# A change to a kernel

A Trainium2 kernel in raw Bass. Each change is traced through the code before it is run; then its result is given, and at the end why.

## The inputs

From the reference program:

~~~python
D_MODEL = 1024
BATCH = 1
SEQ = 256
DEPTH = 1
D_MIX = D_MODEL
LRU_WIDTH = D_MIX // 4
LRU_BLOCKS = 4
LRU_CONV = 4
LRU_C = 8.0
HG_HEADS = 4
HG_DK = 64
HG_DV = 64
HG_CHUNK = 64
ATT_HEADS = 8
ATT_HD = 64
MOBA_BLOCK = 256
MOBA_TOPK = 3
Q_BLOCK = 64
D_FF = 4 * D_MODEL
EPS = 1e-6
NEG = -1e30
TINY = 1e-30
SPLITS = (LRU_WIDTH, LRU_WIDTH,
          HG_HEADS * HG_DK, HG_HEADS * HG_DK, HG_HEADS * HG_DV, HG_HEADS * HG_DV,
          ATT_HEADS * ATT_HD, ATT_HEADS * ATT_HD, ATT_HEADS * ATT_HD)
D_IN = sum(SPLITS)
D_OUT_CAT = LRU_WIDTH + HG_HEADS * HG_DV + ATT_HEADS * ATT_HD
GLA_HEADS = 4
GLA_DK = 128
GLA_DV = 256
GLA_RANK = 16
GLA_TAU = 16.0
GLA_CHUNK = 64
GLA_QK = GLA_HEADS * GLA_DK
GLA_V = GLA_HEADS * GLA_DV
SGU_GROUPS = 8
SGU_CH = D_MODEL // SGU_GROUPS
SGU_W = SGU_GROUPS * SGU_CH
SGU_CHUNK = 128
PEER_HEADS = 8
PEER_NKEYS = 128
PEER_NEXP = PEER_NKEYS * PEER_NKEYS
PEER_DQ = 256
PEER_TOPK = 16
PEER_BLOCK = 128
IN_WIDTH = sum(IN_SIZES)
def setup_inputs(seed=0):
    out = dict(first_inputs(seed))
    for name, value in second_inputs(seed + 1).items():
        if name != "x":
            out[name + "_2"] = value
    return out
def setup_inputs(seed=0):
    import zlib
    import numpy as np
    out = dict(_drawn_inputs(seed))
    spreads = {}
    factors = {'lru_ba': 8.0,
     'lru_bx': 8.0,
     'hg_norm_w': 4.724,
     'lru_out_norm': 2.936,
     'b_ada_2': 4.011,
     'norm1_w_2': 8.0,
     'b_alpha_2': 8.0,
     'gla_norm_w_2': 8.0,
     'sgu_ln_w_2': 8.0,
     'sgu_ln_b_2': 8.0,
     'sgu_b_2': 8.0,
     'norm2_w_2': 8.0,
     'peer_w_q_2': 8.0,
     'peer_keys1_2': 8.0,
     'peer_keys2_2': 8.0,
     'peer_down_2': 8.0,
     'peer_up_2': 8.0,
     'final_norm_w_2': 2.818}
    for name, (base, spread) in spreads.items():
        noise = np.random.default_rng([zlib.crc32(name.encode()), seed]).standard_normal(out[name].shape)
        drawn = base * np.exp(spread * noise) if base else spread * noise
        out[name] = __import__('jax').numpy.asarray(drawn.astype(out[name].dtype))
    for name, factor in factors.items():
        out[name] = (out[name] * factor).astype(out[name].dtype)
    return out
~~~

## The kernel

This version passes the check below. Parts that the changes do not touch are left out, as marked.

~~~python
import concourse.bass as bass
from concourse import mybir
from concourse.alu_op_type import AluOpType as ALU
from contextlib import ExitStack
import numpy as np
F32 = mybir.dt.float32
F32R = mybir.dt.float32r
U32 = mybir.dt.uint32
BF16 = mybir.dt.bfloat16
ACT = mybir.ActivationFunctionType
AX = mybir.AxisListType
P = 128
D = 1024
T = 256
# ... lines 15 to 18 left out
NEXP_ROWS = 128
R = 4
N_IN_F, N_IN_M, N_WOUT, N_FFN, N_IN2_F, N_IN2_M, N_WOUT2, N_WQ, N_PEER = 8, 8, 8, 32, 8, 48, 8, 16, NEXP_ROWS
# ... lines 22 to 25 left out
T_FFN = T_WOUT + N_WOUT
# ... lines 27 to 30 left out
T_PEER = T_WQ + N_WQ
T_UP = T_PEER + N_PEER
T_END = T_UP + N_PEER
HALF = N_PEER // 2
# ... lines 35 to 43 left out
    before = GROUPS[:GROUPS.index(group)]
# ... lines 45 to 65 left out
    before = GROUPS[:GROUPS.index(group)]
# ... lines 67 to 107 left out
def build(nc, x, stream, ada, cols, rows, lru_w, hgmask, causal, alibi, iota, walr, wup, sguw, keys, out):
    ctx = ExitStack()
    with ctx:
# ... lines 111 to 113 left out
        def S(name):
            if name not in sems:
                sems[name] = ctx.enter_context(nc.semaphore(name))
            return sems[name]
# ... lines 118 to 123 left out
        uh = sb("uh", [P, 2, T], F32R)
        ul = sb("ul", [P, 2, T], F32R)
# ... lines 126 to 130 left out
        arena = sb("arena", [P, 32768])
# ... lines 132 to 140 left out
        def take(n, *dims):
            a = arena[:, top[0]:top[0] + n]
# ... lines 143 to 183 left out
        adar2 = arena[:, shared + 4096:shared + 8192].rearrange("p (r n) -> p r n", r=R)
# ... lines 185 to 208 left out
        eqs = arena[:, 16640:16640 + 8 * 16 * NPAIR].rearrange("p (a b) -> p a b", b=NPAIR)
# ... lines 210 to 224 left out
        units3 = arena[:, :].rearrange("p (n t) -> p n t", t=T)
        fin_t = arena[:, 2048:4096].rearrange("p (a d) -> p a d", a=TT)
        fin_g = arena[:, 4096:5120]
        fin_w = arena[:, 5120:6144]
        fin_o = arena[:, 6144:8192].rearrange("p (a d) -> p a d", a=TT)
        last_sq = arena[:, 8192:10240].rearrange("p (a d) -> p a d", a=TT)
        bank = [ctx.enter_context(nc.psum_tensor(f"bank{i}", [P, 512], F32)) for i in range(8)]
# ... lines 232 to 235 left out
        def c_(name, j=None, n=1):
            a, b = COLS[name]
            return col[:, a:b] if j is None else col[:, a + j:a + j + n]
# ... lines 239 to 250 left out
        def _(sp):
            def tile(slot, row, free):
                if free is not None:
# ... lines 254 to 268 left out
            def ada_tile(n, row=None, free=None):
                if free is None and n >= R:
                    free = n - R + 1
                if free is not None:
                    sp.wait_ge(ada_used, free)
                src = ada[n * P:(n + 1) * P, :] if row is None else ada[bass.ds(row, P), :]
                sp.dma_start((adar if n < ADA_FIRST else adar2)[:, n % R, :], src).then_inc(ada_full[n % R], 16)
# ... lines 276 to 287 left out
            first = T_FFN + 10
            with sp.Fori(0, 6) as i:
                for u in range(R):
                    for n in (first + 2 * u, first + 2 * u + 1):
# ... lines 292 to 295 left out
            for n in range(first + 48, T_IN2_F + 8):
# ... lines 297 to 306 left out
            with sp.Fori(0, (T_WOUT2 + 4 - T_IN2_F - 8) // R) as i:
# ... lines 308 to 332 left out
            with sp.Fori(0, (T_UP + HALF - T_WQ) // R - 1) as i:
                for u in range(R):
                    tile(u, i * (R * P) + (T_WQ + 8 + R + u) * P, i * R + (T_WQ + 8 + u + 1))
            sp.wait_ge(S("weighted"), 2 + N_PEER // 2)
            sp.dma_start(xs[:, :], x_spill).then_inc(S("last_in"), 16)
            sp.wait_ge(S("u_lo"), HALF)
            sp.dma_start(fin_g, g_spill).then_inc(S("last_in"), 16)
            sp.dma_start(fin_w, rows[:, 4 * D:5 * D].to_broadcast([P, D])).then_inc(S("last_in"), 16)
            with sp.Fori(0, (T_END - T_UP - HALF - 8) // R) as i:
                for u in range(R):
                    tile(u, i * (R * P) + (T_UP + HALF + 8 + u) * P, i * R + (T_UP + HALF + 8 - R + u + 1))
# ... lines 344 to 351 left out
        def _(pool):
            def lo(slot, count):
                pool.wait_ge(hi_done, count)
                nc.gpsimd.tensor_tensor(wlo[:, slot, :], raw[:, slot, :], whi[:, slot, :].bitcast(F32),
                                        ALU.subtract).then_inc(lo_done, 1)
            def los(a, b):
                with pool.Fori(0, (b - a) // R) as i:
# ... lines 359 to 363 left out
            def rs(name, tt=None):
                a = 2 * (RS_AT + SS[name])
                return st[:, a:a + 2] if tt is None else st[:, a + tt:a + tt + 1]
# ... lines 367 to 419 left out
        def _(act):
            def hi(slot, group, used):
                act.wait_ge(raw_full[slot], group * 16 + 16)
                if used is not None:
                    act.wait_ge(tile_used, used)
                nc.scalar.activation(whi[:, slot, :], raw[:, slot, :], ACT.Copy).then_inc(hi_done, 1)
            def his(a, b):
                with act.Fori(0, (b - a) // R) as i:
# ... lines 428 to 437 left out
            def sums(src, tt, n, scratch, dst, done):
                nc.scalar.activation(scratch[:, tt, 0:n], src, ACT.Square, accum_out=dst[:, tt:tt + 1])\
# ... lines 440 to 442 left out
            def upper_among(group, gains, banks):
                for b in banks:
                    act.wait_ge(acc_ready, acc_filled(group, b))
                    for j in range(2):
                        k = 2 * b + j
                        last = nc.scalar.activation(xh[:, k, :], bank[T_BANKS[b]][:, j * T:(j + 1) * T], ACT.Copy,
                                                    scale=gains[:, k:k + 1])
                    last.then_inc(S("turned_hi"), 1)
            def upper(group, gains=None, first=0, banks=range(4)):
                for b in banks:
                    act.wait_ge(acc_ready, acc_filled(group, b))
                    if gains is None:
                        last = nc.scalar.activation(xh[:, 2 * b:2 * b + 2, :],
                                                    bank[first + b][:, :].rearrange("p (a t) -> p a t", a=2), ACT.Copy)
                    else:
                        for k, src in halves(b):
                            last = nc.scalar.activation(xh[:, k, :], src, ACT.Copy, scale=gains[:, k:k + 1])
                    last.then_inc(S("turned_hi"), 1)
            def upper_shifted(group, gains, shifts, n_affine, at):
                for pair in range(2):
                    act.wait_ge(acc_ready, acc_filled(group, 2 * pair + 1))
                    for k, src in halves(2 * pair + 1, at):
                        own(nc.scalar.activation(src, src, ACT.Identity, scale=gains[:, k:k + 1], bias=shifts[:, k:k + 1]))
                    act.wait_ge(S("affine"), n_affine + pair + 1)
                    own.sync()
                    for b in (2 * pair, 2 * pair + 1):
                        nc.scalar.activation(xh[:, 2 * b:2 * b + 2, :],
                                             bank[at[b]][:, :].rearrange("p (a t) -> p a t", a=2), ACT.Copy)\
# ... lines 471 to 473 left out
            upper("mix_T", c_("mix"), banks=(0, 1))
            hi(1, 0, None)
            upper("mix_T", c_("mix"), banks=(2, 3))
# ... lines 477 to 487 left out
            nc.scalar.activation(xc, bank[1][:, :].rearrange("p (a b) -> p a b", a=2), ACT.Copy)\
# ... lines 489 to 542 left out
            def head_pT(h):
# ... lines 544 to 546 left out
                nc.scalar.activation(pT[:, h % 2, :], bank[3 if h < 6 else h - 2][:, 0:384], ACT.Copy).then_inc(S("a_pT"), 1)
            def y_upper(b):
                act.wait_ge(acc_ready, acc_filled("y_T", b))
                for j in range(2):
                    k = 2 * b + j
                    last = nc.scalar.activation(xh[:, k, :], bank[Y_BANKS[b]][:, j * T:(j + 1) * T], ACT.Copy,
# ... lines 553 to 600 left out
            def unit(slot, n):
# ... lines 602 to 605 left out
                nc.scalar.activation(uh[:, slot, :], u_, ACT.Square)
                nc.scalar.activation(u_, u_, ACT.Square).then_inc(S("ffn_act"), 1)
            def units(base, count):
                def his_of(i, n0):
                    for n in (base + 3 + n0 * 2, base + 4 + n0 * 2):
                        hi(n % R, i + n // R if i is not None else n // R,
                           i * R + (n + 1 - R) if i is not None else n + 1 - R)
# ... lines 613 to 616 left out
                with act.Fori(0, (count - 2) // 2) as j:
# ... lines 618 to 630 left out
            for tt in range(TT):
                act.wait_ge(S("in2_sq"), 2 * tt + 2)
                act.wait_ge(S("roots"), rooted(f"in2{tt}"))
                nc.scalar.activation(xn[:, tt, 512:1024], bank[2 * tt + 1][:, :], ACT.Copy, scale=rs("n1", tt))\
# ... lines 635 to 638 left out
            def read_out(group, tiles_end, dst, func, sum_to=None):
                for b in range(4):
# ... lines 641 to 644 left out
                    extra = {} if sum_to is None else dict(accum_out=sum_to[:, b:b + 1])
# ... lines 646 to 660 left out
            own.sync()
            nc.scalar.activation(t1, t1, ACT.Ln, bias=1.0).then_inc(S("z_ln"), 1)
            his(T_IN2_M + 16 + 3, T_IN2_M + 24 + 3)
            act.wait_ge(S("g_diff"), 1)
            nc.scalar.activation(t2, t1, ACT.Exp, scale=1.0 / 16)
            nc.scalar.activation(t3, t1, ACT.Exp, scale=-1.0 / 16).then_inc(S("g_dec"), 1)
            act.wait_ge(S("g_diffx"), 1)
            nc.scalar.activation(t1[:, :, 0:P], t1[:, :, 0:P], ACT.Exp, scale=-1.0 / 16)
            nc.scalar.activation(t1[:, :, P:T], tG[:, :, P:T], ACT.Exp, scale=1.0 / 16).then_inc(S("g_dec"), 1)
            his(T_IN2_M + 24 + 3, T_IN2_M + 32 + 3)
            act.wait_ge(S("r_out"), 4)
            nc.scalar.activation(xn, mr, ACT.Sigmoid).then_inc(S("r_sig"), 1)
            his(T_IN2_M + 32 + 3, T_IN2_M + 40 + 3)
            read_out("m_ga", T_IN2_M + 40, mga, ACT.Sigmoid)
            act.wait_ge(S("r_gated"), 1)
            act.wait_ge(S("gla_o"), 1)
            for tt in range(TT):
                for h in range(4):
                    nc.scalar.activation(xn[:, tt, h * T:(h + 1) * T],
                                         bank[4 + 2 * tt + h // 2][:, (h % 2) * T:(h % 2 + 1) * T], ACT.Square,
                                         accum_out=gss[:, 4 * tt + h:4 * tt + h + 1]).then_inc(S("gla_ss"), 1)
            upper_of(T_IN2_M + 40 + 3, T_WOUT2 + 2)
            for b in range(3):
                act.wait_ge(acc_ready, acc_filled("m_gb", b))
                nc.scalar.activation(bank[b][:, :], bank[b][:, :], ACT.Sigmoid).then_inc(S("gb_out"), 1)
            upper_of(T_WOUT2 + 2, T_WOUT2 + 3)
            act.wait_ge(tile_used, T_IN2_M + 48)
            nc.scalar.activation(bank[3][:, :], bank[3][:, :], ACT.Sigmoid).then_inc(S("gb_out"), 1)
            upper("merged_T", first=4)
            upper_of(T_WOUT2 + 3, T_WQ)
            upper_of(T_WQ, T_WQ + 1)
            act.wait_ge(S("x3_done"), 2)
            sums(xres[:, 0, :], 0, D, xn, s_(SS["n2"]), S("squares"))
            upper_of(T_WQ + 1, T_WQ + 2)
            for b in (2, 3):
                act.wait_ge(S("x3_done"), b + 1)
                half = slice((b % 2) * 512, (b % 2 + 1) * 512)
                nc.scalar.activation(xn[:, 1, half], xres[:, 1, half], ACT.Square, accum_out=in2_sq[:, b:b + 1])\
                    .then_inc(S("wq_sq"), 1)
            act.wait_ge(S("wq_sq"), 2)
            act.wait_ge(S("roots"), rooted("wq1"))
            nc.scalar.activation(xn[:, 1, 512:1024], xres[:, 1, 512:1024], ACT.Copy, scale=rs("n2", 1))\
                .then_inc(S("wq_right"), 1)
            act.wait_ge(S("gain_set"), 2)
            upper_shifted("wq_T", gain[:, 8:16], mod[:, 16:24], 2, range(4))
            upper_of(T_WQ + 2, T_WQ + R)
            his(T_WQ + R, T_PEER + R)
            act.wait_ge(S("spilled"), 32)
            def expert_units(c, i):
                k = i * R if i is not None else 0
                if c < HALF:
                    act.wait_ge(tile_used, k + (T_PEER + c + 1))
# ... lines 713 to 719 stand in the diff
            EXP_AT = 44
            with act.Fori(0, EXP_AT // R) as i:
                for u in range(R):
                    expert_units(u, i)
            act.wait_ge(S("top_shift"), 1)
            nc.scalar.activation(tg, tg, ACT.Exp).then_inc(S("top_exp"), 1)
            with act.Fori(0, (HALF - EXP_AT) // R) as i:
# ... lines 727 to 735 stand in the diff
                    act.wait_ge(tile_used, k + (T_UP + c + 1 - R))
                if not (c == 0 and i is None):
                    act.wait_ge(S("u_lo"), k + c)
                src = arena[:, c * T:(c + 1) * T] if i is None else arena[:, bass.ds(i * (R * T) + c * T, T)]
                nc.scalar.activation(xh[:, c % R, :], src, ACT.Copy)
                nc.scalar.activation(bank[5][:, 0:T], src, ACT.Copy).then_inc(S("u_hi"), 1)
# ... lines 742 to 750 stand in the diff
                    expert_upper(R + u, i)
            act.wait_ge(S("weighted"), 2 + N_PEER // 2)
            with act.Fori(0, HALF // R - 1) as i:
                for u in range(R):
                    expert_upper(HALF + u, i)
            for c in range(N_PEER - R, N_PEER):
                expert_upper(c, None, ahead=c + 2 < N_PEER)
            for b in range(4):
                act.wait_ge(S("x4_done"), b + 1)
                at = (b // 2, slice((b % 2) * 512, (b % 2 + 1) * 512))
                nc.scalar.activation(last_sq[:, at[0], at[1]], xres[:, at[0], at[1]], ACT.Square,
                                     accum_out=in2_sq[:, b:b + 1]).then_inc(S("last_sq"), 1)
                if b == 1:
                    act.wait_ge(S("fin_weighted"), 2)
                    act.wait_ge(S("roots"), rooted("last0"))
                    nc.scalar.activation(fin_o[:, 0, :], fin_t[:, 0, :], ACT.Copy, scale=rs("out", 0))\
                        .then_inc(S("out_first"), 1)
            act.wait_ge(S("fin_weighted"), 4)
            act.wait_ge(S("roots"), rooted("last1"))
            nc.scalar.activation(fin_o[:, 1, 512:1024], fin_t[:, 1, 512:1024], ACT.Copy, scale=rs("out", 1))\
                .then_inc(S("out_right"), 1)
        @block.tensor
        def _(pe):
            def f_tile(slot, count, dst, turned=None, ks=range(KC)):
                pe.wait_ge(lo_done, count)
                for k in ks:
                    if turned and k % 2 == 0:
                        pe.wait_ge(S("turned_lo"), turn(turned, 4, k // 2 + 1))
                    h_, l_ = whi[:, slot, k * P:(k + 1) * P], wlo[:, slot, k * P:(k + 1) * P]
                    nc.tensor.matmul(dst, h_, xh[:, k, :], start=(k == 0), stop=False)
                    nc.tensor.matmul(dst, h_, xl[:, k, :], start=False, stop=False)
                    last = nc.tensor.matmul(dst, l_, xh[:, k, :], start=False, stop=(k == KC - 1))
                if KC - 1 in ks:
                    last.then_inc(tile_used, 1)
            def first_two(base, turned, between):
                for ks in (range(KC // 2), range(KC // 2, KC)):
                    for n in (base, base + 1):
                        f_tile_wide(n % R, n + 1, bank[4 + n % 2][:, :], turned, ks)
                        if ks[0] == 0:
                            between(n - base)
            def f_tile_wide(slot, count, dst, turned=None, ks=range(KC)):
                pe.wait_ge(lo_done, count)
                for k in ks:
                    if turned and k % 2 == 0:
                        pe.wait_ge(S("turned_lo"), turn(turned, 4, k // 2 + 1))
                    h_, l_ = whi[:, slot, k * P:(k + 1) * P], wlo[:, slot, k * P:(k + 1) * P]
                    if k < KC - 1:
                        nc.tensor.matmul(dst, h_, xhl[:, :, k, :], start=(k == 0), stop=False)
                        nc.tensor.matmul(dst[:, 0:T], l_, xh[:, k, :], start=False, stop=False)
                    else:
                        nc.tensor.matmul(dst[:, 0:T], l_, xh[:, k, :], start=False, stop=False)
                        nc.tensor.matmul(dst, h_, xhl[:, :, k, :], start=False, stop=True).then_inc(tile_used, 1)
            def m_tile(slot, count, ah, al, group=None, start=False, final=False, banks=range(4),
                       used=True):
                pe.wait_ge(lo_done, count)
                start = start or group is not None
                for b in banks:
                    tt, half = b // 2, b % 2
                    cs = slice(half * 512, (half + 1) * 512)
                    ts = slice(tt * P, (tt + 1) * P)
                    if group is not None:
                        name, n = acc_freed(group, b)
                        pe.wait_ge(S(name), n)
                    nc.tensor.matmul(bank[b][:, :], ah[:, ts], whi[:, slot, cs], start=start, stop=False)
                    nc.tensor.matmul(bank[b][:, :], ah[:, ts], wlo[:, slot, cs], start=False, stop=False)
                    last = nc.tensor.matmul(bank[b][:, :], al[:, ts], whi[:, slot, cs], start=False, stop=final)
                    if used and b == banks[-1]:
                        last.then_inc(tile_used, 1)
                    elif final:
                        last.then_inc(acc_ready, 1)
            def m_group(a, group, turned=None, before=lambda k: None, within={}):
                for k in range(KC):
# ... lines 823 to 825 left out
                    def part(**kw):
                        m_tile((a + k) % R, a + k + 1, xh[:, k, :], xl[:, k, :], group if k == 0 else None,
                               final=(k == KC - 1), **kw)
                    if k in within:
                        part(banks=(0, 1), used=False)
                        within[k]()
                        part(banks=(2, 3))
                    else:
                        part()
            def m_group_by_banks(a, group, late, turned=None, before=lambda k: None, within={}, ahead=lambda b, k: None,
                                 order=range(4)):
                def tile(k, **kw):
                    m_tile((a + k) % R, a + k + 1, xh[:, k, :], xl[:, k, :], final=(k == KC - 1), **kw)
                for k in range(KC - late):
# ... lines 840 to 843 left out
                    if k in within:
                        tile(k, banks=(0, 1), used=False, **kw)
                        within[k]()
                        tile(k, banks=(2, 3), **kw)
                    else:
                        tile(k, **kw)
                for b in order:
                    for k in range(KC - late, KC):
# ... lines 852 to 854 left out
                        tile(k, banks=(b,), used=b == 3)
            def turn_of(group, src, ready, tt, bs):
                for b in bs:
# ... lines 858 to 862 left out
                    for j in range(2):
                        k = 2 * b + j
                        last = nc.tensor.transpose(bank[turn_bank(group, b)][:, j * T + tt * P:j * T + (tt + 1) * P],
                                                   src[:, tt, k * P:(k + 1) * P], ident[:, :])
                    if tt:
                        last.then_inc(acc_ready, 1)
            def transposes(group, name, src, first=0, tts=range(TT)):
                for tt in tts:
                    pe.wait_ge(S("wq_left" if tt else "wq_first"), 1)
                    for b in range(4):
# ... lines 873 to 877 left out
                        for j in range(2):
                            k = 2 * b + j
                            last = nc.tensor.transpose(bank[first + b][:, j * T + tt * P:j * T + (tt + 1) * P],
                                                       src[:, tt, k * P:(k + 1) * P], ident[:, :])
                        if tt:
                            last.then_inc(acc_ready, 1)
            def keep_warm(n, dst):
                for _ in range(n):
                    nc.tensor.matmul(dst, uh[:, 0, 0:P], uh[:, :, :].rearrange("p a t -> p (a t)"), start=True, stop=True)
# ... lines 887 to 912 left out
            def level_scores(n):
# ... lines 914 to 916 left out
                elif n < 6:
                    pe.wait_ge(S("h_acc"), 2 * n)
                elif n == 8:
# ... lines 920 to 1088 left out
            def pairs(base, count, group, name, name_of_turn):
                def m_of(slot, count_, u, ready, **kw):
                    pe.wait_ge(S(name + "_lo"), ready)
                    m_tile(slot, count_, uh[:, u, :], ul[:, u, :], **kw)
                first_two(base, name_of_turn, x1_turn)
                m_of((base + 2) % R, base + 3, 0, 1, group=group)
                with pe.Fori(0, (count - 2) // 2) as j:
# ... lines 1096 to 1194 left out
            with pe.Fori(0, N_WQ // R - 1) as i:
# ... lines 1196 to 1203 left out
                for j in range(4):
                    n = 4 * q + j
                    tt, m = n // 16, n % 16
                    last = nc.tensor.matmul(bank[q % 4][:, j * P:(j + 1) * P], pq[:, m, tt * P:(tt + 1) * P],
                                            ky[:, m % 2, :], start=True, stop=True)
                last.then_inc(S("sc_mm"), 1)
            def expert_f(c, i):
                k = i * R if i is not None else 0
                if i is not None or c >= 2:
                    pe.wait_ge(S("expert_act"), k + (c - 1))
                f_tile(c % R, k + (T_PEER + c + 1), bank[4 + c % 2][:, 0:T])
            def weights8(j, i):
                pe.wait_ge(S("onehot"), (i * 12 if i is not None else 0) + (2 * j + 2))
                pe.wait_ge(S("weighted"), (i * 6 if i is not None else 0) + max(2, j + 1))
                for t_ in range(8):
                    slot = (2 * j + t_ // 4) % 3
                    for part in range(3):
                        last = nc.tensor.matmul(bank[6 + j % 2][:, t_ * HALF:(t_ + 1) * HALF], oneB[slot][:, t_ % 4, :],
                                                oneA[:, slot, part, t_ % 4, :], start=(part == 0), stop=(part == 2))
                last.then_inc(S("weights_made"), 1)
            for c in range(R):
                expert_f(c, None)
            CHOSEN_AT = 56
            with pe.Fori(0, CHOSEN_AT // R - 1) as i:
                for u in range(R):
                    expert_f(R + u, i)
            pe.wait_ge(S("chosen"), 1)
            for j, src in enumerate((t1f, t2f, tg)):
                for tt in range(TT):
                    last = nc.tensor.transpose(bank[6 + j // 2][:, (j % 2) * T + tt * P:(j % 2) * T + (tt + 1) * P],
                                               src[:, 8 * tt:8 * tt + 8, :], ident[:, :])
            last.then_inc(S("chosen_T"), 1)
            with pe.Fori(0, (HALF - CHOSEN_AT) // R) as i:
                for u in range(R):
                    expert_f(CHOSEN_AT + u, i)
            def expert_f_wide(c, i):
                k = i * 12 if i is not None else 0
                pe.wait_ge(S("expert_act"), k + (c - 1))
                f_tile_wide(c % R, k + (T_PEER + c + 1), bank[4 + c % 2][:, :])
            for u in range(4):
                if u % 2 == 0:
                    weights8(u // 2, None)
                expert_f_wide(HALF + u, None)
            with pe.Fori(0, (HALF - 4) // 12) as i:
                for u in range(4, 16):
                    if u % 2 == 0:
                        weights8(u // 2, i)
                    expert_f_wide(HALF + u, i)
            def expert_m(c, i, per=R, **kw):
                k = i * per if i is not None else 0
                pe.wait_ge(S("u_lo"), k + (c + 1))
                m_tile(c % R, k + (T_UP + c + 1), xh[:, c % R, :], xl[:, c % R, :], **kw)
# ... lines 1256 to 1262 stand in the diff
                        weights8((HALF + c) // 2, i)
                    expert_m(c, i, per=12)
            with pe.Fori(0, HALF // R - 1) as i:
                for u in range(R):
                    expert_m(HALF + u, i)
            expert_m(N_PEER - R, None)
            for b in range(4):
                for c in range(N_PEER - R + 1, N_PEER):
                    expert_m(c, None, final=(c == N_PEER - 1), banks=(b,), used=b == 3)
        @block.vector
        def _(v):
            own = Steps(v, S("dve_steps"))
            tst, tsc, ttt, stt = nc.vector.tensor_tensor, nc.vector.tensor_scalar, nc.vector.tensor_tensor, \
                nc.vector.scalar_tensor_tensor
            def rs(name, tt):
                a = 2 * (RS_AT + SS[name]) + tt
                return st[:, a:a + 1]
            def turned(name, gains, first=0, banks=range(4), at=range(8)):
                for b in banks:
                    v.wait_ge(S("turned_hi"), turn(name, 4, b + 1))
                    if gains is None:
                        last = ttt(xl[:, 2 * b:2 * b + 2, :], bank[at[first + b]][:, :].rearrange("p (a t) -> p a t", a=2),
                                   xh[:, 2 * b:2 * b + 2, :].bitcast(F32), ALU.subtract)
                    else:
                        for j in range(2):
                            k = 2 * b + j
                            last = stt(xl[:, k, :], bank[b][:, j * T:(j + 1) * T], gains[:, k:k + 1],
                                       xh[:, k, :].bitcast(F32), ALU.mult, ALU.subtract)
                    last.then_inc(S("turned_lo"), 1)
            def turned_shifted(group, name, gains, shifts, at):
                for b in (0, 2):
                    v.wait_ge(acc_ready, acc_filled(group, b))
                    for j in range(2):
                        k = 2 * b + j
                        src = bank[at[b]][:, j * T:(j + 1) * T]
                        last = tsc(src, src, gains[:, k:k + 1], shifts[:, k:k + 1], ALU.mult, ALU.add)
                    last.then_inc(S("affine"), 1)
                turned(name, None, at=at)
            def turned_among(name, gains, banks):
                for b in banks:
                    v.wait_ge(S("turned_hi"), turn(name, 4, b + 1))
                    for j in range(2):
                        k = 2 * b + j
                        last = stt(xl[:, k, :], bank[T_BANKS[b]][:, j * T:(j + 1) * T], gains[:, k:k + 1],
                                   xh[:, k, :].bitcast(F32), ALU.mult, ALU.subtract)
                    last.then_inc(S("turned_lo"), 1)
            def ada_tile(n):
                g, m = n // 4, n % 4
                acc_ = bank[7 if n < R else 6 if n < ADA_FIRST else 4][:, :]
                w_ = (adar if n < ADA_FIRST else adar2)[:, n % R, :]
                v.wait_ge(ada_full[n % R], 16 * (n // R + 1))
                if n:
# ... lines 1315 to 1317 left out
                for j in range(2):
                    k = 2 * m + j
                    src = w_[:, j * 512:(j + 1) * 512]
                    if k == 0:
                        ins = tsc(acc_, src, sil[:, 0:1], None, ALU.mult)
                    else:
                        ins = stt(ada_sum(g) if k == KC - 1 else acc_, src, sil[:, k:k + 1], acc_, ALU.mult, ALU.add)
# ... lines 1325 to 1345 left out
            def in_f(n):
                v.wait_ge(tile_used, n + 1 if n < N_IN_F else T_IN_QK + n - N_IN_F + 1)
                k = F_ORDER[n]
                d_, src = zF[:, k, :], bank[4 + n % 2][:, 0:T]
                stt(d_, src, 0.125 if k in (8, 9, 10, 11) else 1.0, mix_r, ALU.mult, ALU.mult)\
                    .then_inc(S("in_f"), 1)
            def chunks(a, n, dst, done):
                with v.Fori(0, n // 2) as i:
                    for u in range(2):
                        v.wait_ge(tile_used, i * 2 + (a + u + 1))
                        d_ = dst[:, bass.ds(i * 2 + u, 1), :]
                        src = bank[4 + u][:, :].rearrange("p (a b t) -> p a t b", a=1, b=2)
                        nc.vector.tensor_reduce(d_, src, AX.X, ALU.add).then_inc(done, 1)
# ... lines 1359 to 1373 left out
            def totals(h):
                even_odd = lambda t_: t_.rearrange("p (a two) -> p a two", two=2)
                src, copy_ = even_odd(tot(h)), even_odd(tot_copy(h))
                for dst in (tot(2 * h), tot_copy(2 * h)):
                    own(ttt(dst.unsqueeze(2), src[:, :, 0:1], copy_[:, :, 1:2], ALU.mult))
# ... lines 1379 to 1429 left out
            def level_acc(n):
                for odd in range(2):
# ... lines 1432 to 1434 left out
                    src = bank[4 + odd][:, :].rearrange("p (a b) -> p a b", a=4)
                    dst = att[:, 4 * odd:4 * odd + 4, :]
                    mk = msk[:, min(n, 5):min(n, 5) + 1, :].bitcast(U32).to_broadcast([P, 4, P])
                    if n:
                        nc.vector.copy_predicated(dst, mk, src).then_inc(S("h_acc"), 1)
                    else:
                        ttt(dst, src, ident[:, :].unsqueeze(1).to_broadcast([P, 4, P]), ALU.mult)\
# ... lines 1442 to 1481 left out
            def a_soft(h):
# ... lines 1483 to 1485 left out
                stt(sc[:, h % 2, :], ali, -2.0 ** -(h + 1), bank[2 if h < 6 else h - 2][:, 0:384], ALU.mult, ALU.subtract)\
                    .then_inc(S("a_raw"), 1)
                v.wait_ge(S("a_raw"), h + 1)
                for tt, (a, b) in enumerate(((0, 128), (128, 384))):
                    last = nc.vector.tensor_reduce(nmx[:, 2 * h + tt:2 * h + tt + 1], sc[:, h % 2, a:b], AX.X, ALU.min)
                last.then_inc(S("a_max"), 1)
            def y_lower(b):
                v.wait_ge(S("turned_hi"), turn("y", 4, b + 1))
                for j in range(2):
                    k = 2 * b + j
                    last = stt(xl[:, k, :], bank[Y_BANKS[b]][:, j * T:(j + 1) * T], c_("ygain", k),
                               xh[:, k, :].bitcast(F32), ALU.mult, ALU.subtract)
# ... lines 1498 to 1514 left out
            nc.vector.tensor_reduce(hss, h2.rearrange("p a (h e) -> p (a h) e", h=4), AX.X, ALU.add)\
# ... lines 1516 to 1575 left out
            for i in range(N_FFN):
# ... lines 1577 to 1582 left out
                nc.vector.tensor_reduce(u_, bank[4 + i % 2][:, :].rearrange("p (a t) -> p t a", a=2), AX.X, ALU.add)\
                    .then_inc(S("ffn_sum"), 1)
                v.wait_ge(S("ffn_act"), i + 1)
                ttt(ul[:, i % 2, :], u_, uh[:, i % 2, :].bitcast(F32), ALU.subtract).then_inc(S("ffn_lo"), 1)
# ... lines 1587 to 1629 left out
            def in2_f(n):
                v.wait_ge(tile_used, T_IN2_F + n + 1)
                nc.vector.tensor_reduce(qk[:, n, :], bank[2 + n % 2][:, :].rearrange("p (a t) -> p t a", a=2), AX.X,
# ... lines 1633 to 1676 left out
            own(stt(t2, t2, 0.0, t1, ALU.min, ALU.subtract))
# ... lines 1678 to 1686 left out
            ttt(v8(t1), v8(tG), v8(tG)[:, :, 63:64].to_broadcast([P, 8, P]), ALU.subtract).then_inc(S("g_diff"), 1)
            read_out("m_v", T_IN2_M + 24, mv, "v_out")
            v.wait_ge(S("g_dec"), 1)
            ttt(t1[:, :, 0:P], tG[:, :, 0:P], tG[:, :, P - 1:P].to_broadcast([P, 4, P]), ALU.subtract)\
# ... lines 1691 to 1733 left out
            turned("merged", None, first=4, banks=(0, 1))
# ... lines 1735 to 1738 left out
            turned("merged", None, first=4, banks=(2, 3))
# ... lines 1740 to 1793 left out
            ttt(tg, tv, tv[:, :, 0:1].to_broadcast([P, 16, 16]), ALU.subtract).then_inc(S("top_shift"), 1)
# ... lines 1795 to 1798 left out
            for tt in range(TT):
# ... lines 1800 to 1810 left out
                        own(ttt(e4[:, l + j // 2, ks], hits[j],
                                cidx[:, 8 * tt + l + j // 2, :].unsqueeze(1).to_broadcast([P, 8, NPAIR]), ALU.mult))
                    own.sync()
                own(nc.vector.tensor_reduce(tid[:, ls, :].rearrange("p a b -> p (a b)"), eqs, AX.X, ALU.add))
                own.sync()
            own(nc.vector.tensor_copy(tiu.bitcast(U32), tid)); own.sync()
            own(tsc(tp.bitcast(U32), tiu.bitcast(U32), 7, None, ALU.logical_shift_right))
            own(tsc(tiu.bitcast(U32), tiu.bitcast(U32), 127, None, ALU.bitwise_and)); own.sync()
            own(nc.vector.tensor_copy(t1f, tp.bitcast(U32)))
            own(nc.vector.tensor_copy(t2f, tiu.bitcast(U32)))
            v.wait_ge(S("top_exp"), 1)
            own(nc.vector.tensor_reduce(tsm, tg, AX.X, ALU.add)); own.sync()
            own(nc.vector.reciprocal(trs, tsm)); own.sync()
            ttt(tg, tg, trs.unsqueeze(2).to_broadcast([P, 16, 16]), ALU.mult).then_inc(S("chosen"), 1)
            v.wait_ge(S("chosen_T"), 1)
            own(nc.vector.tensor_copy(picks[:, 2, :], bank[7][:, 0:T])); own.sync()
            own(ttt(rest, bank[7][:, 0:T], picks[:, 2, :], ALU.subtract)); own.sync()
            own(nc.vector.tensor_copy(picks[:, 3, :], rest)); own.sync()
            own(ttt(picks[:, 4, :], rest, picks[:, 3, :], ALU.subtract)); own.sync()
            for j in range(2):
                nc.vector.tensor_copy(picks[:, j, :], bank[6][:, j * T:(j + 1) * T]).then_inc(S("weighted"), 1)
            v.wait_ge(S("weighted"), 2)
            def iota_into(b, src):
                own(nc.vector.tensor_copy(bank[b][:, 0:P], src)); own.sync()
            def tokens(n, q, i):
                return slice(n * q, n * q + n) if i is None else bass.ds(i * 48 + n * q, n)
            def onehots(half, q, i):
                g = HALF * half + q
                k = (0 if i is None else i * 12) + g
                if g >= 3:
                    v.wait_ge(S("weights_made"), (0 if i is None else i * 6) + ((g - 3) // 2 + 1))
                ts, slot = tokens(4, q, i), g % 3
                if g:
                    v.wait_ge(S("onehot"), k)
                bc = lambda s_, n: picks[:, s_, ts].unsqueeze(2).to_broadcast([P, 4, n])
                own_bank = bank[4 if half and q >= 3 else 0]
                counts = own_bank[:, 0:P].unsqueeze(1)
                same = own_bank[:, P:P + 4 * HALF].rearrange("p (t n) -> p t n", t=4)
                ttt(same, bc(0, HALF), counts[:, :, HALF * half:HALF * (half + 1)].to_broadcast([P, 4, HALF]),
                    ALU.is_equal).then_inc(S("same"), 1)
                ttt(oneB[slot], bc(1, P), counts.to_broadcast([P, 4, P]), ALU.is_equal)
                v.wait_ge(S("same"), k + 1)
                ttt(oneA[:, slot], same.unsqueeze(1).to_broadcast([P, 3, 4, HALF]),
                    picks[:, 2:5, ts].unsqueeze(3).to_broadcast([P, 3, 4, HALF]), ALU.mult).then_inc(S("onehot"), 1)
            def weigh(half, j, i):
                n = HALF // 2 * half + j
                v.wait_ge(S("weights_made"), (0 if i is None else i * 6) + (n + 1))
                dst = units3[:, HALF * half:HALF * (half + 1), tokens(8, j, i)]
                ttt(dst, dst, bank[6 + n % 2][:, :].rearrange("p (t n) -> p n t", t=8), ALU.mult)\
                    .then_inc(S("weighted"), 1)
            def lower(c, i, per=R):
                k = 0 if i is None else i * per
# ... lines 1863 to 1875 stand in the diff
                elif half == 0:
                    onehots(1, q - HALF, i)
            def down_pair(j, i):
                onehots_next(0, 2 * j + 3, i)
                weigh(0, j, i)
# ... lines 1881 to 1886 stand in the diff
                if 2 * j + 2 < HALF:
                    lower(2 * j + 2, i, per=12)
                weigh(1, j, i)
                onehots_next(1, 2 * j + 4, i)
                if 2 * j + 2 < HALF:
                    lower(2 * j + 3, i, per=12)
            iota_into(0, iot)
            for q in range(3):
                onehots(0, q, None)
# ... lines 1896 to 1906 stand in the diff
                    for j in range(2, 8):
                        pair(j, i)
                for j in range(26, 32):
                    pair(j, None)
            with v.Fori(0, HALF // R) as i:
                for u in range(R):
                    lower(HALF + u, i)
            v.wait_ge(S("last_in"), 48)
            for b in range(4):
                filled("peer", b, T_END)
                tt, cs = b // 2, slice((b % 2) * 512, (b % 2 + 1) * 512)
                own(ttt(bank[b][:, :], bank[b][:, :], fin_g[:, cs], ALU.mult)); own.sync()
                ttt(xres[:, tt, cs], xres[:, tt, cs], bank[b][:, :], ALU.add).then_inc(S("x4_done"), 1)
                v.wait_ge(S("x4_done"), b + 1)
                ttt(fin_t[:, tt, cs], xres[:, tt, cs], fin_w[:, cs], ALU.mult).then_inc(S("fin_weighted"), 1)
            v.wait_ge(S("fin_weighted"), 4)
            v.wait_ge(S("roots"), rooted("last1"))
            tsc(fin_o[:, 1, 0:512], fin_t[:, 1, 0:512], rs("out", 1), None, ALU.mult).then_inc(S("out_left"), 1)
def f_tiles(w):
    n = w.shape[1] // P
    return w.reshape(KC, P, n, P).transpose(2, 1, 0, 3).reshape(n, P, D)
def columns(v_):
    return v_.reshape(-1, P).T
def interleave(f, m):
    order = [f[0]]
    for i in range(len(f) - 1):
        order += [f[i + 1], m[i]]
    return order + [m[len(m) - 1]]
def kernel(**inputs):
    import concourse.bacc as bacc
    from concourse.bass_utils import run_bass_kernel_spmd
    a = {k: np.asarray(v_) for k, v_ in inputs.items()}
    w_in, w_in2 = a["w_in"][0], a["w_in_2"][0]
    at = np.cumsum([0, 512, 512, 1024, 1024, 16, 1024, 1024, 1024, 1024])
    q2, k2, v2, r2, alr, su, sv, ga, gb = (w_in2[:, at[j]:at[j + 1]] for j in range(9))
    in_f = list(f_tiles(np.concatenate([w_in[:, 0:1024], w_in[:, 1536:2560]], 1))[F_ORDER])
    tiles = in_f[:N_IN_F]
    tiles += list(np.concatenate([w_in[:, 1024:1536], w_in[:, 2560:3072]], 1).reshape(KC, P, D))
    tiles += in_f[N_IN_F:]
    tiles += list(a["w_out"][0].reshape(KC, P, D))
    tiles += interleave(f_tiles(a["w_ff1"][0]), a["w_ff2"][0].reshape(N_FFN, P, D))
    tiles += list(f_tiles(np.concatenate([q2, k2], 1)))
    for w in (sv, su, v2, r2, ga, gb):
        tiles += list(w.reshape(KC, P, D))
    tiles += list(a["w_out_2"][0].reshape(KC, P, D))
    tiles += list(f_tiles(a["peer_w_q_2"][0]))
    down = a["peer_down_2"][0].reshape(N_PEER, P, KC, P).transpose(0, 3, 2, 1).reshape(N_PEER, P, D)
    tiles += list(down) + list(a["peer_up_2"][0].reshape(N_PEER, P, D))
    hg = a["hg_norm_w"][0]
    b_ada = a["b_ada_2"][0].reshape(6, D)
    w_ada = a["w_ada_2"][0].reshape(4, 2, P, 6, 2, 512)[:, :, :, [0, 1, 3, 4, 2, 5]]
    w_ada = w_ada.transpose(3, 4, 0, 2, 1, 5).reshape(N_ADA * P, D)
# ... lines 1959 to 1998 left out
~~~

## The check

Each version is built for the chip and then run in the instruction-level simulator with its race detector on. The run must end, and the outputs must be finite and agree with the reference within bounds. A version can fail by a data race, a semaphore race, a deadlock, NaN or inf, wrong values, a read of memory that it has not written, or a refusal by the build. The simulator fills memory that was never written with NaN and refuses most reads of bytes that still belong to an earlier tile. The race detector takes semaphore waits and drains, with what follows from them, as order. Queue order serves between TensorE's matmuls and transposes, except in the row-tile case below; on another engine it does not order a compute instruction's write after an earlier compute instruction's read, whatever the distance. It also counts as data races, when nothing orders them, two engines on one PSUM bank and 32-partition quadrant, reads included; two matmuls from different row tiles of one tiling mode into one bank and quadrant; and two Pool instructions in which different Q7 cores both read or both write the same 16 partitions, the cores being counted from each operand's start partition. A wait on an engine's compute instruction covers its earlier compute instructions. Most reads of SBUF or PSUM bytes last written under another tensor's name are refused, padding included.

## Change 1, to the kernel above

~~~diff
--- before.py
+++ after.py
@@ -713,7 +713,7 @@
                 else:
                     act.wait_ge(S("expert_sum"), k + (c - HALF + 1))
                 dst = arena[:, c * T:(c + 1) * T] if i is None else arena[:, bass.ds(i * (R * T) + c * T, T)]
-                src = bank[(4 if c < HALF else 1) + c % 2][:, 0:T]
+                src = bank[5 if c == N_PEER - 1 else (4 if c < HALF else 1) + c % 2][:, 0:T]
                 nc.scalar.activation(dst, src, ACT.Gelu).then_inc(S("expert_act"), 1)
                 n = T_PEER + c + R
                 hi(n % R, (i + n // R) if i is not None else n // R, k + (n + 1 - R))
@@ -727,9 +727,20 @@
                 for u in range(R):
                     expert_units(EXP_AT + u, i)
             act.wait_ge(S("weighted"), 2)
-            with act.Fori(0, HALF // R) as i:
+            with act.Fori(0, HALF // R - 1) as i:
                 for u in range(R):
                     expert_units(HALF + u, i)
+            def first_upper(c):
+                src = arena[:, c * T:(c + 1) * T]
+                nc.scalar.activation(uh[:, c, :], src, ACT.Copy)
+                nc.scalar.activation(bank[3][:, c * T:(c + 1) * T], src, ACT.Copy).then_inc(S("u_hi"), 1)
+            for c in range(N_PEER - R, N_PEER - 2):
+                expert_units(c, None)
+            act.wait_ge(S("weighted"), 2 + HALF // 2)
+            first_upper(0)
+            expert_units(N_PEER - 2, None)
+            first_upper(1)
+            expert_units(N_PEER - 1, None)
             def expert_upper(c, i, ahead=True):
                 k = i * R if i is not None else 0
                 if not (c < R and i is None):
@@ -742,9 +753,8 @@
                 n = T_UP + c + 2
                 if ahead and n >= T_UP + R:
                     hi(n % R, (i + n // R) if i is not None else n // R, k + (n + 1 - R))
-            act.wait_ge(S("weighted"), 2 + HALF // 2)
             act.wait_ge(S("expert_act"), N_PEER)
-            for c in range(R):
+            for c in range(2, R):
                 expert_upper(c, None)
             with act.Fori(0, HALF // R - 1) as i:
                 for u in range(R):
@@ -1256,7 +1266,19 @@
             for c in range(4):
                 if c % 2 == 0:
                     weights8((HALF + c) // 2, None)
-                expert_m(c, None, start=(c == 0))
+                if c == 0:
+                    first = (0, T_UP + 1, uh[:, 0, :], ul[:, 0, :])
+                    pe.wait_ge(S("u_lo"), 1)
+                    pe.wait_ge(S("expert_act"), N_PEER - 1)
+                    m_tile(*first, start=True, banks=(1, 2), used=False)
+                    pe.wait_ge(S("counts_moved"), 1)
+                    m_tile(*first, start=True, banks=(0,), used=False)
+                    pe.wait_ge(S("u_lo"), 2)
+                    m_tile(*first, start=True, banks=(3,))
+                elif c == 1:
+                    m_tile(1, T_UP + 2, uh[:, 1, :], ul[:, 1, :])
+                else:
+                    expert_m(c, None)
             with pe.Fori(0, (HALF - 4) // 12) as i:
                 for c in range(4, 16):
                     if c % 2 == 0:
@@ -1863,13 +1885,18 @@
                 v.wait_ge(S("u_hi"), k + (c + 1))
                 ttt(xl[:, c % R, :], bank[5][:, 0:T], xh[:, c % R, :].bitcast(F32), ALU.subtract)\
                     .then_inc(S("u_lo"), 1)
+            def first_lower(c):
+                v.wait_ge(S("u_hi"), c + 1)
+                ttt(ul[:, c, :], bank[3][:, c * T:(c + 1) * T], uh[:, c, :].bitcast(F32), ALU.subtract)\
+                    .then_inc(S("u_lo"), 1)
             def summed(c, i):
                 k = 0 if i is None else i * 12
                 v.wait_ge(tile_used, k + (T_PEER + HALF + c + 1))
                 if c >= 2:
                     v.wait_ge(S("expert_act"), k + (HALF + c - 1))
                 both_ = bank[4 + c % 2][:, :].rearrange("p (a t) -> p t a", a=2)
-                nc.vector.tensor_reduce(bank[1 + c % 2][:, 0:T], both_, AX.X, ALU.add).then_inc(S("expert_sum"), 1)
+                dst = bank[5 if c == HALF - 1 and i is None else 1 + c % 2][:, 0:T]
+                nc.vector.tensor_reduce(dst, both_, AX.X, ALU.add).then_inc(S("expert_sum"), 1)
             def onehots_next(half, q, i):
                 if q < HALF:
                     onehots(half, q, i)
@@ -1881,6 +1908,11 @@
                 summed(2 * j, i)
                 if j < HALF // 2 - 1:
                     onehots_next(0, 2 * j + 4, i)
+                else:
+                    first_lower(0)
+                    onehots(1, 2, None)
+                    nc.vector.tensor_copy(bank[4][:, 0:P], bank[0][:, 0:P]).then_inc(S("counts_moved"), 1)
+                    v.wait_ge(S("counts_moved"), 1)
                 summed(2 * j + 1, i)
             def up_pair(j, i):
                 onehots_next(1, 2 * j + 3, i)
@@ -1896,11 +1928,8 @@
             v.wait_ge(S("expert_act"), HALF)
             for half, pair in ((0, down_pair), (1, up_pair)):
                 if half:
-                    onehots(1, 2, None)
+                    first_lower(1)
                     v.wait_ge(S("expert_act"), N_PEER)
-                    iota_into(4, bank[0][:, 0:P])
-                    lower(0, None)
-                    lower(1, None)
                 for j in range(2):
                     pair(j, None)
                 with v.Fori(0, 4) as i:
~~~

### Trace

**Step 1. The hunks in order.**
- ACT `expert_units`: the source of unit 127 becomes bank 5 instead of bank 2.
- ACT loop: `Fori(0, HALF // R - 1)` covers units 64 to 123. Units 124 to 127 are unrolled, with `first_upper(0)` before 126 and `first_upper(1)` before 127. `first_upper(c)` writes `uh[:, c, :]` and `bank[3][:, c*T:(c+1)*T]` and increments `u_hi`.
- ACT: the `weighted` 34 wait moves up; `expert_upper` starts at c = 2.
- PE: tile T_UP is split by banks (1, 2), 0, 3, with waits on `u_lo`, `expert_act` 127 and `counts_moved`. Tile T_UP+1 reads `uh[:, 1]`, `ul[:, 1]`.
- DVE: `first_lower(c)` reads half of bank 3 and writes `ul[:, c, :]`. `summed(63)` writes bank 5.
- DVE `down_pair(31)`: `first_lower(0)`, `onehots(1, 2)` and a copy of the counts from bank 0 to bank 4 now stand between `summed(62)` and `summed(63)`.
- DVE before the second half: `first_lower(1)`; `iota_into(4, ...)`, `lower(0)` and `lower(1)` go.

**Step 2. Unit 127 through bank 5.** `summed(63)` reads bank 5 at columns t and 256+t and writes column t. No later output reads a column already overwritten, since t' > t and the other operand is at 256 or above. It waits on `tile_used` T_PEER+128, so PE has finished bank 5. ACT unit 127 waits `expert_sum` ≥ 64 before reading. ACT next writes bank 5 in `expert_upper(2)`, after `act.wait_ge(S("expert_act"), N_PEER)`, which covers its own earlier read. This closes.

**Step 3. Does the ACT/DVE/PE cycle hang?** ACT stops at `weighted` ≥ 34, which needs `weigh(0, 31)`, which needs `weights_made` 32. PE issues `weights8(31)` before tile 126, needing `onehot` 64 and `weighted` 32, both reached in pair 30. Tile 126 needs `expert_act` 125 (unit 124), and tile 127 needs 126 (unit 125); ACT passes both before its stop. The `hi` calls of units 124 and 125 need peer tiles 124 and 125 used, whose own waits are `expert_act` 123 and 124. `summed(62)` needs tile 126 and `expert_act` 125. `first_lower(0)` needs `u_hi` 1. No cycle appears.

**Step 4. Counts of `onehot`.** Pair 30 calls `onehots(1, 0)` and pair 31 begins with `onehots(1, 1)`, giving 66. `onehots(1, 2)` has g = 66, waits `weights_made` 32 and `onehot` 66, and uses slot 0. `weights8(31)` read slots 2 and 0 and is finished by `weights_made` 32; `weights8(32)` reads slots 1 and 2. The counts agree.

**Step 5. Could the copy into bank 4 overtake the read by `summed(62)`?** DVE queue order is not enough for that. `onehots(1, 2)` contains `v.wait_ge(S("same"), k + 1)`, a wait for 67, on an increment issued after `summed(62)`, so it covers that read. PE's last write of bank 4 is tile 126, already awaited by `summed(62)`. ACT reads units 126 and 127 from banks 1 and 5. The copy has one PSUM input and a float32 PSUM output, which VectorE may do. The own wait on `counts_moved` orders the later reads in bank 4.

**Step 6. PE's first up tile.** Banks 1 and 2: `expert_act` ≥ 127 covers units up to 126, hence bank 1 (126) and bank 2 (125); unit 127 no longer uses bank 2. Bank 0: `counts_moved` covers the last `onehots` there. Bank 3: `u_lo` ≥ 2 covers both `first_lower` reads. Only the last part increments `tile_used`. `u_lo` then runs 1, 2 from `first_lower` and 3 from `lower(2)`, matching `expert_m(2)`. The removed `u_lo` waits of `expert_upper(0)` and `(1)` remain to be examined.

**Step 7. Bank 3 between the two halves.** ACT's order is `first_upper(0)` (`u_hi` 1), unit 126, `first_upper(1)`. DVE's order is `summed(62)` (`expert_sum` 63), then `first_lower(0)`, which reads `bank[3][:, 0:256]`. The suspicion is: does `first_upper(1)`, writing `bank[3][:, 256:512]` on ACT, wait for that read?

The waits between on ACT are as follows.
- `act.wait_ge(S("expert_sum"), k + (c - HALF + 1))` with c = 126 asks for 63. That is met by `summed(62)`, the instruction just before `first_lower(0)`, so it does not cover it.
- `hi` for n = T_UP+2 waits `raw_full` of slot 2, and `tile_used` ≥ T_UP−1, which is peer tile 126. PE issued that tile needing only `expert_act` 125, with no `u_lo` wait in the peer down tiles.
- `first_upper` itself has no wait at all.

The old path had `act.wait_ge(S("u_lo"), k + c)` inside `expert_upper` for c = 1, and the new function carries no such line. The SP lines that load these tiles are partly left out, but tile T_UP+2 must land before its `hi`, and the printed `u_lo` wait in SP is for HALF, later.

**Step 8. Does the column split save it?** The halves are disjoint, columns 0–255 and 256–511, but both are in bank 3 on all four quadrants. The Trainium skill's PSUM page says that two different engines on one bank and quadrant collide even at disjoint columns, and names ScalarE against VectorE among the pairs. The check counts this as a data race. The opposite order, `first_upper(1)` finishing before `first_lower(0)`, is not enforced either: DVE waits only `u_hi` 1. The pair is unordered in both directions.

**Step 9. Remaining places.** `uh` and `ul` keep their own tensors, F32R as the matmuls take; earlier PE readers printed are in the FFN phase and `keep_warm`, before the awaited peer tiles. Hidden callers of `keep_warm` cannot be read. `first_upper` reads arena units 0 and 1 only after `weighted` 34, so both are fully weighted. `first_lower(1)` waits `u_hi` 2, after which ACT does not write bank 3 again. `expert_upper(2)` keeps its `u_lo` ≥ 2 wait.

**Step 10. Weighing.** Values, counts and progress hold together. The single fault found is bank 3: the DVE read in `first_lower(0)` and the ACT write in `first_upper(1)` have no semaphore between them on any schedule. The forecast is that the race detector reports a data race of the PSUM bank kind there.

Verdict before the run: it fails with a data race (chance of passing: 6 in 100).

### Result

The version failed with a data race.

~~~text
PsumBankConflict: PSUM bank conflict (core 0): Activation WRITE(bank3) and the earlier DVE READ(bank3) both use PSUM bank 3, partitions 0-31, and nothing orders them: the earlier instruction is DVE instruction #1145 and engine Activation is only synchronized with DVE instructions through #1144.
Prior Instruction I-8238 : DVE TensorTensor wait:S[u_hi]>=1 out=[dt.float32r@ul_set:[[512, 128], [1, 256]]] in=[dt.float32@bank3_set:[[512, 128], [1, 256]], dt.float32@uh_set:[[512, 128], [1, 256]]] op=AluOpType.subtract  update:S[u_lo]++1
Current Instruction I-1803 : ACT Activation out=[dt.float32@bank3_set+256:[[512, 128], [1, 256]]] in=[dt.float32@arena_set+256:[[32768, 128], [1, 256]], 0, 1, 0] func=ActivationFunctionType.Copy  update:S[u_hi]++1
~~~

## Trying a fix

Steps 7 and 8 found this fault. Activation I-1803 is `first_upper(1)`, writing bank 3 from column 256; DVE #1145 is `first_lower(0)`. `expert_sum` 63 covers DVE only through #1144, `summed(62)`. A wait for `u_lo` 1 must precede the write.

~~~diff
--- before.py
+++ after.py
@@ -732,4 +732,6 @@
                     expert_units(HALF + u, i)
             def first_upper(c):
+                if c:
+                    act.wait_ge(S("u_lo"), c)
                 src = arena[:, c * T:(c + 1) * T]
                 nc.scalar.activation(uh[:, c, :], src, ACT.Copy)
~~~

`u_lo` reaches 1 only when `first_lower(0)` completes, so the second write of bank 3 follows that read. No cycle arises: `first_lower(0)` needs `u_hi` 1 and `summed(62)`, both reachable before unit 127. The second increment of `u_lo` follows `u_hi` 2, hence the new wait, so the count is safe. The remaining risk is a conflict hidden behind this one, in bank 0, 4 or 5 or in left-out lines. Chance of passing: 88 in 100.

The patched version stopped with an error in the simulator.

~~~text
RuntimeError: an output partially overlaps an input of the same instruction, and the engine reads and writes as it goes rather than reading the whole input first, so it would read bytes it has already written. Use disjoint tensors, an exact alias, or a layout whose writes trail its reads.
~~~

### A second try, on top of the first

The first try's fault is gone: the bank 3 conflict is no longer reported, and another fault that it hid now shows. The message names no instruction, but `summed(63)` fits it: its output is `bank[5][:, 0:T]`, and its input `both_` is all of `bank[5]`, columns 0 to 511. The change set this off by naming bank 5 in `dst`. Step 2 argued from column order, yet a partial overlap is refused. The sum needs a disjoint place outside bank 2, which the early matmuls take. Columns 256 to 511 of bank 4 serve: `summed(62)` has been awaited there, the counts hold columns 0 to 127, and `onehots(1, 3)` writes there only after `expert_act` 128. Unit 127 must read the same place.

~~~diff
--- before.py
+++ after.py
@@ -714,5 +714,5 @@
                     act.wait_ge(S("expert_sum"), k + (c - HALF + 1))
                 dst = arena[:, c * T:(c + 1) * T] if i is None else arena[:, bass.ds(i * (R * T) + c * T, T)]
-                src = bank[5 if c == N_PEER - 1 else (4 if c < HALF else 1) + c % 2][:, 0:T]
+                src = bank[4][:, T:2 * T] if c == N_PEER - 1 else bank[(4 if c < HALF else 1) + c % 2][:, 0:T]
                 nc.scalar.activation(dst, src, ACT.Gelu).then_inc(S("expert_act"), 1)
                 n = T_PEER + c + R
@@ -1898,5 +1898,5 @@
                     v.wait_ge(S("expert_act"), k + (HALF + c - 1))
                 both_ = bank[4 + c % 2][:, :].rearrange("p (a t) -> p t a", a=2)
-                dst = bank[5 if c == HALF - 1 and i is None else 1 + c % 2][:, 0:T]
+                dst = bank[4][:, T:2 * T] if c == HALF - 1 and i is None else bank[1 + c % 2][:, 0:T]
                 nc.vector.tensor_reduce(dst, both_, AX.X, ALU.add).then_inc(S("expert_sum"), 1)
             def onehots_next(half, q, i):
~~~

Input in bank 5 and output in bank 4 cannot overlap. Unit 127 waits for `expert_sum` 64, after the counts copy and the sum; DVE returns to bank 4 only after `expert_act` 128, and PE's printed up tiles use banks 0 to 3, 6 and 7. The counts stay untouched below column 128. No semaphore count changes. What remains is a fault later in the second half that neither run has reached. Chance of passing: 86 in 100.

The patched version passed the check.

The run confirms both repairs together; the `u_lo` wait alone was not seen to pass, and the patched version was not run on a chip. The patch cures both faults. It gives up the overlap of `first_upper(1)` with `first_lower(0)`, and bank 5 as the place of the last sum. The wait could also stand just before the bank 3 activation, since the copy into `uh` has no part in the conflict; that placement was not run. The second try's "a partial overlap is refused" is too wide: the message itself lets through an exact alias or a layout whose writes trail its reads.

## Why change 1 failed

Bank 3: the deciding rule comes from the Trainium skill and the check alike: two engines on one bank and 32-partition quadrant, with nothing to order them, conflict even at disjoint columns. Before the change these units were staged through bank 5 in `expert_upper`, where unit 1 waited `u_lo` ≥ 1.

The last sum: the simulator refuses an output such as this one, which partly overlaps its own instruction's input, unless it takes the layout as one whose writes trail its reads. Step 2's argument, that later outputs read no overwritten column, did not satisfy it. Before the change `summed(63)` read bank 5 and wrote bank 2, so the two were disjoint; the patched version makes them disjoint again.

On the bank conflict a run on a chip could go wrong: the skill measured ScalarE writes against VectorE reads raising `PSUM_COLLISION`, with colliding reads mostly wrong. Whether the two overlap in time here is not run. For the last sum no wrong value on a chip is shown: by step 2's column order each write follows the reads of its column, so that part of the patch is known only to answer the simulator's refusal.

The trace in hindsight. The forecast of a data race was right, but not complete. Step 7 decided it; step 8 supplied the bank rule.

Step 2, "This closes.": the waits hold, yet the simulator refuses the in-place sum in bank 5. Step 10, "Values, counts and progress hold together", therefore passed over a second fault, which showed only once the bank 3 wait was in.

Step 3, "both reached in pair 30": `onehot` 64 is, but `weighted` 32 = 2 + 30 comes with `weigh(0, 29)` in pair 29.

Step 6, "The removed `u_lo` waits of `expert_upper(0)` and `(1)`": unit 0 had none, by `if not (c == 0 and i is None)`.

Step 7, "needing only `expert_act` 125": tile 126 also waits `lo_done` and stands behind the `onehot` 64 and `weighted` 32 waits of `weights8(31)`; none of these covers the read.

Step 9's remark on hidden `keep_warm` callers rested on left-out lines.

To carry over. When two staging transfers are moved into halves of one PSUM bank, check that a wait orders the one engine's next write against the other engine's read: a wait on that read's increment, or on that of a later compute instruction of its engine, does so, and one on the instruction before it does not; disjoint columns do not separate them. When a result is moved to another bank, check also that it does not land on part of the same instruction's input in a layout that the simulator refuses.
